# A change to a kernel

A Trainium2 kernel in Tile. Each change is traced through the code before it is run; then its result is given, and at the end why.

## The inputs

From the reference program:

~~~python
D_MODEL = 1024
BATCH = 1
SEQ = 256
DEPTH = 1
N_MIXERS = 2
EPS = 1e-6
ATT_Q_HEADS = 16
ATT_KV_HEADS = 4
ATT_GROUP = ATT_Q_HEADS // ATT_KV_HEADS
ATT_HEAD_DIM = 64
WINDOW = 128
ATT_BLOCK = 128
REL_BUCKETS = 32
REL_MAX_DIST = 128
RET_HEADS = 4
RET_QK_DIM = D_MODEL // RET_HEADS
RET_V_DIM = 2 * RET_QK_DIM
RET_CHUNK = 128
ROPE_BASE = 10000.0
FFN_HIDDEN = -(-8 * D_MODEL // (3 * 256)) * 256
DEPTH_2 = 2
GRID_W = 64
CTX_LEN = 256
LN_EPS = 1e-5
HEAD_DIM = 64
N_HEADS_A = D_MODEL // (2 * HEAD_DIM)
V_DIM = 2 * HEAD_DIM
QK_W = N_HEADS_A * 2 * HEAD_DIM
V_W = N_HEADS_A * V_DIM
ATTN_OUT = V_W
ATTN_SCALE = HEAD_DIM ** -0.5
Q_BLOCK = 128
ROPE_AXIS_PAIRS = HEAD_DIM // 4
CHUNK = 128
SGU_GROUPS = 4
SGU_W = D_MODEL // 2
SGU_GC = SGU_W // SGU_GROUPS
AB_IN = 2 * QK_W + V_W + 2 * SGU_W
AB_OUT = ATTN_OUT + SGU_W
AB_SPLITS = [QK_W, 2 * QK_W, 2 * QK_W + V_W, 2 * QK_W + V_W + SGU_W]
POOL_WINDOWS = (2, 4, 8, 16)
N_POOL_GROUPS = len(POOL_WINDOWS)
P_HEADS = 8
def setup_inputs(seed=0):
    out = dict(first_inputs(seed))
    for name, value in second_inputs(seed + 1).items():
        if name != "x":
            out[name + "_2"] = value
    return out
def setup_inputs(seed=0):
    import zlib
    import numpy as np
    out = dict(_drawn_inputs(seed))
    spreads = {}
    factors = {'att_sink': 64.0,
     'mix_norm_pre': 3.535,
     'mix_norm_post': 2.702,
     'ffn_norm_post': 3.246,
     'ada_b_2': 2.995,
     'diff_lam_2': 5.476,
     'diff_norm_g_2': 23.652,
     'sgu_ln_g_2': 22.225,
     'sgu_ln_b_2': 45.488,
     'sgu_b_2': 7.431,
     'pool_scale_2': 4.878}
    for name, (base, spread) in spreads.items():
        noise = np.random.default_rng([zlib.crc32(name.encode()), seed]).standard_normal(out[name].shape)
        drawn = base * np.exp(spread * noise) if base else spread * noise
        out[name] = __import__('jax').numpy.asarray(drawn.astype(out[name].dtype))
    for name, factor in factors.items():
        out[name] = (out[name] * factor).astype(out[name].dtype)
    return out
~~~

## The kernel

This version passes the check below. Parts that the changes do not touch are left out, as marked.

~~~python
import math
from contextlib import ExitStack
import numpy as np
import concourse.bass as bass
import concourse.tile as tile
from concourse import mybir
from concourse._compat import with_exitstack
F32 = mybir.dt.float32
F32R = mybir.dt.float32r
F16 = mybir.dt.float16
I32 = mybir.dt.int32
U32 = mybir.dt.uint32
AF = mybir.ActivationFunctionType
OP = mybir.AluOpType
AX = mybir.AxisListType.X
P = 128
D = 1024
KD = 8
NTOK = 256
FFT = 22
# ... lines 21 to 24 left out
NEG = -3.0e38
GSC = 16384.0
PAIRS = [(a, 16 // (a + 1)) for a in range(16)]
NCAND = sum(n for _, n in PAIRS)
C_MPRE, C_MPOST, C_FPRE, C_FPOST = 0, 8, 16, 24
C_AB1, C_AB2 = 32, 80
# ... lines 31 to 35 left out
@with_exitstack
def tile_two_blocks(ctx: ExitStack, tc: tile.TileContext, t: dict, taps=None):
    nc = tc.nc
# ... lines 39 to 52 stand in the diff
    p_dr = ctx.enter_context(tc.tile_pool(name="dr", bufs=1, space=bass.MemoryType.DRAM))
    def tap(name, src, view=None):
        if name in taps:
            nc.sync.dma_start(out=taps[name] if view is None else view(taps[name]), in_=src)
    def tap_acc(name, acc):
        if name in taps:
            for i in range(4):
                y = s1(512)
                nc.vector.tensor_copy(out=y, in_=acc[i])
                tap(name, y, lambda a, i=i: a[i // 2 * P:i // 2 * P + P, i % 2 * 512:i % 2 * 512 + 512])
    def mm(shape):
        n = int(np.prod(shape[1:]))
        b = ps_mm.tile([P, 512], F32, tag="mm", name="mm")
        v = b[:, 0:n]
        if len(shape) == 3:
            v = v.rearrange("p (a b) -> p a b", b=shape[2])
        return v
    def acc_tile():
        return [mm([P, 512]) for _ in range(4)]
    def t4(n=1024, dt=F32):
        b = p_t4.tile([P, 1024], F32, tag="t4", name="t4")
        if dt != F32:
            b = b.bitcast(dt)
        return b[:, 0:n]
# ... lines 77 to 81 left out
    def big(dt=F32):
        return p_big.tile([P, 4096], dt, tag="big", name="big")
    def big_T(dt, n=16):
        b = big(dt).rearrange("p (k n) -> p k n", n=NTOK)
# ... lines 86 to 92 stand in the diff
    nc.sync.dma_start(out=c_row, in_=t["c"].partition_broadcast(P))
    nc.sync.dma_start(out=cols, in_=t["cols"])
    nc.sync.dma_start(out=kst, in_=t["kst"])
# ... lines 96 to 111 left out
    def load(src, shape=None):
        r = p_raw.tile([P, 1024], F32, tag="raw", name="raw")
        v = r if shape is None else r.rearrange(shape[0], **shape[1])
        nc.sync.dma_start(out=v, in_=src)
        return r
    def split(r, lo_eng=None):
        hi = p_hi.tile([P, 1024], F32R, tag="hi", name="hi")
        lo = p_lo.tile([P, 1024], F32R, tag="lo", name="lo")
        nc.scalar.activation(out=hi, in_=r, func=AF.Copy)
        (lo_eng or nc.vector).tensor_tensor(out=lo, in0=r, in1=hi.bitcast(F32), op=OP.subtract)
        return hi, lo
    def hilo(src, hi, lo, lo_eng=None):
        nc.scalar.activation(out=hi, in_=src, func=AF.Copy)
        (lo_eng or nc.vector).tensor_tensor(out=lo, in0=src, in1=hi.bitcast(F32), op=OP.subtract)
    def mm3(out, pairs):
        n = len(pairs)
        for i, (sh, sl, mh, ml) in enumerate(pairs):
# ... lines 129 to 131 left out
    def gemm_t(out, wh, wl, hT):
        wh = wh.rearrange("p (k c) -> p k c", c=P)
        wl = wl.rearrange("p (k c) -> p k c", c=P)
        mm3(out, [(wh[:, k, :], wl[:, k, :], hT[0][:, k, :], hT[1][:, k, :]) for k in range(KD)])
    def gemm_n(acc, sT, wh, wl, first, last):
        sh, sl = sT
        for hf in range(2):
            o = acc[hf * 2:hf * 2 + 2]
            w = [slice(c * 512, c * 512 + 512) for c in range(2)]
            tk = slice(hf * P, hf * P + P)
            for c in range(2):
                nc.tensor.matmul(o[c], lhsT=sh[:, tk], rhs=wh[:, w[c]], start=first, stop=False)
            for c in range(2):
                nc.tensor.matmul(o[c], lhsT=sh[:, tk], rhs=wl[:, w[c]], start=False, stop=False)
            for c in range(2):
                nc.tensor.matmul(o[c], lhsT=sl[:, tk], rhs=wh[:, w[c]], start=False, stop=last)
    def silu_row(row):
        nc.scalar.activation(out=row, in_=row, func=AF.Silu)
        return row
    mods = [const.tile([P, 48], F32, name=f"mod{i}") for i in range(4)]
    def ada(w, row, mod, bcol, chunks):
        for j in chunks:
            r = load(w[j])
            nc.vector.scalar_tensor_tensor(out=r, in0=r, scalar=1.0, in1=row, op0=OP.mult, op1=OP.mult,
                                           accum_out=mod[:, j:j + 1])
            if j % 8 == 7:
                s = slice(j - 7, j + 1)
                nc.vector.tensor_tensor(out=mod[:, s], in0=mod[:, s], in1=cols[:, bcol + j - 7:bcol + j + 1],
                                        op=OP.add)
            yield
    pending = []
    def pump(n):
        while n > 0 and pending:
            try:
                next(pending[0])
                n -= 1
            except StopIteration:
                pending.pop(0)
    def drain():
        pump(10 ** 6)
    def row_of(col8):
        out = t4()
        for q in range(2):
            b = mm([P, 4, P])
            for i in range(4):
                nc.tensor.matmul(b[:, i, :], lhsT=col8[:, q * 4 + i:q * 4 + i + 1].to_broadcast([P, P]), rhs=ident,
                                 start=True, stop=True)
            nc.scalar.activation(out=out[:, q * 512:q * 512 + 512], in_=b.rearrange("p a b -> p (a b)"), func=AF.Copy)
        return out
    def row_dma(src):
        r = t4()
        nc.sync.dma_start(out=r, in_=src.partition_broadcast(P))
        return r
    def cmul(a, b):
        o = p_sm.tile([P, 8], F32, tag="c8", name="c8")
        nc.vector.tensor_tensor(out=o, in0=a, in1=b, op=OP.mult)
        return o
    def fold(sc, sh, g=None, b=None):
        s = p_sm.tile([P, 8], F32, tag="c8", name="c8")
        if g is None:
            nc.vector.tensor_scalar(out=s, in0=sc, scalar1=1.0, scalar2=None, op0=OP.add)
            return s, sh
        nc.vector.scalar_tensor_tensor(out=s, in0=sc, scalar=1.0, in1=g, op0=OP.add, op1=OP.mult)
        if b is None:
            return s, sh
        o = p_sm.tile([P, 8], F32, tag="c8", name="c8")
        nc.vector.scalar_tensor_tensor(out=o, in0=sc, scalar=1.0, in1=b, op0=OP.add, op1=OP.mult)
        nc.vector.tensor_tensor(out=o, in0=o, in1=sh, op=OP.add)
        return s, o
    def to_T(src, sc, sh, dst, tapname=None):
        for q in range(4):
            b = mm([P, 2, NTOK])
            for i in range(2):
                dc = q * 2 + i
                for hf in range(2):
                    nc.tensor.transpose(b[:, i, hf * P:hf * P + P], src[:, hf, dc * P:dc * P + P], ident)
            f = s1(512).rearrange("p (a b) -> p a b", b=NTOK)
            for i in range(2):
                dc = q * 2 + i
                nc.vector.tensor_scalar(out=f[:, i, :], in0=b[:, i, :], scalar1=sc[:, dc:dc + 1],
                                        scalar2=sh[:, dc:dc + 1], op0=OP.mult, op1=OP.add)
            if tapname:
                tap(tapname, f, lambda a, q=q: a[:, q * 2:q * 2 + 2, :])
            s = slice(q * 2, q * 2 + 2)
            hilo(f, dst[0][:, s, :], dst[1][:, s, :])
        return dst
# ... lines 218 to 225 stand in the diff
            nc.scalar.activation(out=s1(512), in_=chunks[i], func=AF.Square, accum_out=ss[:, i:i + 1])
        s4 = ss.rearrange("p (a b) -> p a b", b=2)
        r = sm(2)
        nc.vector.tensor_tensor(out=r, in0=s4[:, :, 0], in1=s4[:, :, 1], op=OP.add)
        rsqrt(r, r, EPS, 1.0 / D)
        return r
    def chunks_of(x):
        return [x[:, i // 2, (i % 2) * 512:(i % 2) * 512 + 512] for i in range(4)]
    def rms_nat(src, dst):
        r = rms_scale(chunks_of(src))
# ... lines 236 to 242 stand in the diff
            tmp = s1(512)
# ... lines 244 to 250 stand in the diff
                tmp = s1(512)
                nc.vector.tensor_tensor(out=tmp, in0=acc[i], in1=grow[:, (i % 2) * 512:(i % 2) * 512 + 512], op=OP.mult)
                nc.vector.scalar_tensor_tensor(out=xc[i], in0=xc[i], scalar=ALPHA, in1=tmp, op0=OP.mult, op1=OP.add)
            mv = ln_stats(X[:, hf, :])
            nc.vector.tensor_scalar(out=n_out[:, hf, :], in0=X[:, hf, :], scalar1=mv[0], scalar2=mv[1],
                                    op0=OP.subtract, op1=OP.mult)
        for hf in range(2):
            tmp = t4()
            nc.gpsimd.tensor_tensor(out=tmp, in0=n_out[:, hf, :], in1=lgrow, op=OP.mult)
            nc.gpsimd.tensor_tensor(out=X[:, hf, :], in0=tmp, in1=lbrow, op=OP.add)
    def ln_stats(src):
        n = src.shape[-1]
        k = n // 512
        st = p_sm.tile([P, 2, 6], F32, tag="st", name="st")
        for i in range(k):
            nc.vector.bn_stats(out=st[:, i, :], in_=src[:, i * 512:i * 512 + 512])
# ... lines 267 to 271 left out
    crow = silu_row(c_row)
    mod1 = mods[0]
    for _ in ada(t["ada1"], crow, mod1, C_AB1, range(0, 16)):
        pass
    rb = const.tile([32, 16], F32, name="rb")
    nc.sync.dma_start(out=rb, in_=t["rel_bias"])
    oh = t4(512)
    nc.sync.dma_start(out=oh[0:32, :], in_=t["relhot"][0:32, :])
    msk = t4(512)
    nc.sync.dma_start(out=msk[0:16, :], in_=t["relhot"][32:48, :])
    b = mm([P, 512])
    nc.tensor.matmul(b[0:16, :], lhsT=rb, rhs=oh[0:32, :], start=True, stop=True)
    nc.vector.tensor_tensor(out=msk[0:16, :], in0=b[0:16, :], in1=msk[0:16, :], op=OP.add)
    btab = p_dr.tile([16, 512], F32, name="btab")
    nc.sync.dma_start(out=btab, in_=msk[0:16, :])
    biases = [big()[:, 0:8 * 384].rearrange("p (h k) -> p h k", k=384) for _ in range(2)]
    bt = btab[:, :]
    for i in range(2):
        nc.sync.dma_start(out=biases[i], in_=bass.AP(tensor=bt.tensor, offset=bt.offset + 8 * i * 512,
# ... lines 291 to 300 stand in the diff
    kT = B2[:, 2048:2560].rearrange("p (j n) -> p j n", n=NTOK)
    vR = B2[:, 2560:3072].rearrange("p (s c) -> p s c", c=NTOK)
    kv = B2[:, 3072:4096].rearrange("p (s c) -> p s c", c=512)
    acc = [mm([P, 512]) for _ in range(2)]
    for k2 in range(4):
        wh, wl = split(load(t["att_kv"][k2]))
        for kk in range(2):
            k = k2 * 2 + kk
            w = slice(kk * 512, kk * 512 + 512)
            for hf in range(2):
                o = acc[hf]
                tk = slice(hf * P, hf * P + P)
                nc.tensor.matmul(o, lhsT=hT[0][:, k, tk], rhs=wh[:, w], start=(k == 0), stop=False)
                nc.tensor.matmul(o, lhsT=hT[0][:, k, tk], rhs=wl[:, w], start=False, stop=False)
                nc.tensor.matmul(o, lhsT=hT[1][:, k, tk], rhs=wh[:, w], start=False, stop=(k == 7))
    for hf in range(2):
        nc.scalar.activation(out=kv[:, hf, :], in_=acc[hf], func=AF.Copy)
    b = mm([P, 2, NTOK])
    for j in range(2):
        for hf in range(2):
            nc.tensor.matmul(b[:, j, (1 - hf) * P:(2 - hf) * P], lhsT=kv[:, hf, j * P:j * P + P], rhs=rev,
                             start=True, stop=True)
    nc.scalar.activation(out=kT, in_=b, func=AF.Copy)
    b = mm([P, 2, NTOK])
# ... lines 325 to 331 stand in the diff
        nc.scalar.activation(out=qT[:, j, :], in_=b, func=AF.Copy, scale=0.125)
    oTh, oTl = big_T(F32R, 8)
    pT_all = big()
    pT_buf = [pT_all[:, 512 * i:512 * i + 512].rearrange("p (s q) -> p s q", q=NTOK) for i in range(8)]
    st = {}
    def a_scores(u):
# ... lines 338 to 340 left out
        pr = slice(64 * par, 64 * par + 64)
        sk = sink[:, head:head + 1]
        b = mm([P, 2, NTOK])
        for hf in range(2):
            nc.tensor.matmul(b[:, hf, :], lhsT=qT[pr, j, hf * P:hf * P + P], rhs=kT[pr, kt, :], start=True, stop=True)
        lg = s1(512).rearrange("p (s q) -> p s q", q=NTOK)
        for hf in range(2):
# ... lines 348 to 354 left out
        for hf in range(2):
# ... lines 356 to 361 left out
        for hf in range(2):
# ... lines 363 to 365 left out
    def a_transpose(u):
        lg = st.pop(("p", u))
        b = mm([P, 2, NTOK])
# ... lines 369 to 372 left out
        nc.scalar.activation(out=pT, in_=b, func=AF.Copy)
        st["t", u] = pT
    def a_values(u):
        j, par = divmod(u, 2)
        pT = st.pop(("t", u))
        if par == 0:
            st["o", j] = mm([P, NTOK])
        o = st["o", j]
        kvh = 2 * (j // 4) + par
        for s in range(2):
            nc.tensor.matmul(o[64 * par:64 * par + 64, :], lhsT=vR[:, s, kvh * 64:kvh * 64 + 64], rhs=pT[:, s, :],
# ... lines 384 to 392 stand in the diff
            a_values(u - 3)
        pump(1)
    acc = acc_tile()
    for k in range(8):
        wh, wl = split(load(t["att_o"][k]))
        gemm_n(acc, (oTh[:, k, :], oTl[:, k, :]), wh, wl, k == 0, k == 7)
# ... lines 399 to 410 stand in the diff
    c2_row = CB[:, 2048:3072]
    cc_row = CB[:, 3072:4096]
    nc.sync.dma_start(out=c2_row, in_=t["c_2"].partition_broadcast(P))
    crow2 = silu_row(c2_row)
    nc.sync.dma_start(out=cc_row, in_=t["c_ctx"].partition_broadcast(P))
    ccrow = silu_row(cc_row)
    mod2, mod3, modc = mods[1], mods[2], mods[3]
    pending.append(ada(t["ada2"][0], crow2, mod2, C_AB2, range(0, 16)))
    pending.append(ada(t["ada2"][0], ccrow, modc, C_AB2, range(0, 16)))
    pending.append(ada(t["ada2"][0], crow2, mod2, C_AB2, range(16, 48)))
    uh, ul = big_T(F32R)[0], big_T(F32R)[0]
    uh2, ul2 = big_T(F32R, 8)
    uT = [(uh[:, j, :], ul[:, j, :]) if j < 16 else (uh2[:, j - 16, :], ul2[:, j - 16, :]) for j in range(FFT)]
    for j in range(FFT):
        b = mm([P, 2, NTOK])
        for s in range(2):
            wh, wl = split(load(t["ffn_in"][s * FFT + j]))
            gemm_t(b[:, s, :], wh, wl, hT)
        a = s1()
        nc.scalar.activation(out=a, in_=b[:, 0, :], func=AF.Silu)
# ... lines 431 to 447 stand in the diff
    to_T(cx, sc, sh, cT)
    sc, sh = fold(mod2[:, 8:16], mod2[:, 0:8])
    hT = to_T(X, sc, sh, hT_tiles(), "ab_hx")
    lamv = t4(256)
# ... lines 452 to 461 left out
    QB = big()
    qT = QB[:, 0:2048].rearrange("p (h n) -> p h n", n=NTOK)
    gv = QB[:, 2048:3072].rearrange("p (s c) -> p s c", c=512)
    gu = QB[:, 3072:4096].rearrange("p (s c) -> p s c", c=512)
    kT = big().rearrange("p (h n) -> p h n", n=512)
    vA = big().rearrange("p (s c) -> p s c", c=D)
    rpi = 0
    def rope_T(o, hf, dst):
        nonlocal rpi
        x3 = o.rearrange("p (g z f) -> p g z f", z=2, f=32)
        a, bb = x3[:, :, 0, :], x3[:, :, 1, :]
        cs = cosT[:, hf, 0:32].unsqueeze(1).to_broadcast([P, 8, 32])
        sn = sinT[:, hf, 0:32].unsqueeze(1).to_broadcast([P, 8, 32])
        r = rp[rpi % 2]
        rpi += 1
        r3 = r.rearrange("p (g z f) -> p g z f", z=2, f=32)
        tb = s1(512).rearrange("p (z g f) -> p z g f", z=2, f=32)
        nc.vector.tensor_tensor(out=tb[:, 0], in0=bb, in1=sn, op=OP.mult)
        nc.vector.tensor_tensor(out=tb[:, 1], in0=a, in1=sn, op=OP.mult)
        nc.vector.tensor_tensor(out=r3[:, :, 0, :], in0=a, in1=cs, op=OP.mult)
# ... lines 482 to 485 left out
    def nat_T(r, dst):
        bt = mm([P, 4, P])
# ... lines 488 to 502 stand in the diff
                w = slice(kk * 512, kk * 512 + 512)
                for (s, hf, o) in srcs:
                    tk = slice(hf * P, hf * P + P)
# ... lines 506 to 511 stand in the diff
                rope_T(o4[hf], hf, qT[:, q4:q4 + 4, hf * P:hf * P + P])
        elif gidx < 4:
            for hf in range(2):
                rope_T(o4[hf], hf, kT[:, q4:q4 + 4, 256 + hf * P:256 + hf * P + P])
            for hf in range(2):
                r = rp[2 + hf]
                nc.scalar.activation(out=r, in_=o4[2 + hf], func=AF.Copy)
                nat_T(r, kT[:, q4:q4 + 4, hf * P:hf * P + P])
        elif gidx < 6:
            for i in range(4):
                nc.scalar.activation(out=vA[:, (i + 2) % 4, gidx % 2 * 512:gidx % 2 * 512 + 512], in_=o4[i],
                                     func=AF.Copy)
# ... lines 524 to 536 stand in the diff
                                op1=OP.mult)
        nc.gpsimd.tensor_tensor(out=gv[:, hf, :], in0=gv[:, hf, :], in1=lg_row[:, 0:512], op=OP.mult)
        nc.gpsimd.tensor_tensor(out=gv[:, hf, :], in0=gv[:, hf, :], in1=lg_row[:, 512:1024], op=OP.add)
        b = mm([P, 4, P])
        for g in range(4):
            nc.tensor.matmul(b[:, g, :], lhsT=sws[:, g, :], rhs=gv[:, hf, g * P:g * P + P], start=True, stop=True)
        for g in range(4):
            nc.vector.scalar_tensor_tensor(out=gu[:, hf, g * P:g * P + P], in0=b[:, g, :],
                                           scalar=cols[:, C_SGUB + g:C_SGUB + g + 1],
                                           in1=gu[:, hf, g * P:g * P + P], op0=OP.add, op1=OP.mult)
    for g2 in range(2):
        b = mm([P, 2, NTOK])
        for i in range(2):
# ... lines 550 to 557 stand in the diff
        h, hf = divmod(u, 2)
        dn = sm(2)
        e2 = t4()
        e = [e2[:, 0:512], e2[:, 512:1024]]
        for m in range(2):
            b = mm([P, 512])
            pr = slice(64 * m, 64 * m + 64)
# ... lines 565 to 575 left out
    def d_transpose(u):
        p = st.pop(("p", u))
        bt = mm([P, 4, P])
        for s in range(4):
            nc.tensor.transpose(bt[:, s, :], p[:, s * P:s * P + P], ident)
        aT = rp[u % 4].rearrange("p (s q) -> p s q", q=P)
        nc.scalar.activation(out=aT, in_=bt, func=AF.Copy)
        st["t", u] = aT
    def d_values(u):
        h, hf = divmod(u, 2)
        aT = st.pop(("t", u))
        if hf == 0:
            st["o", h] = mm([P, 2, P])
# ... lines 589 to 604 left out
    def d_out(h):
        on = st.pop(("n", h))
        b = mm([P, NTOK])
        for z in range(2):
# ... lines 609 to 618 stand in the diff
            d_values(u - 3)
        if u >= 5 and u % 2 == 1 and (u - 5) // 2 < 8:
            d_out((u - 5) // 2)
# ... lines 622 to 653 stand in the diff
            g = e2 // 8
            b = mm([P, 2, NTOK])
            for i in range(2):
                wh, wl = split(load(t["u"][li, e2 * 2 + i]), lo_eng)
# ... lines 658 to 677 stand in the diff
            ti4 = tif.rearrange("p (h z) k -> p h z k", z=2)
            nc.vector.tensor_scalar(out=ti4[:, :, 0, :], in0=ti4[:, :, 0, :], scalar1=float(P), scalar2=None,
# ... lines 680 to 683 left out
            for a in range(9):
                for (dst, src, eng) in ((cs, tv4, nc.vector), (ci, ti4, nc.gpsimd)):
                    if a < 8:
                        n = PAIRS[a][1]
                        eng.tensor_tensor(out=dst[:, :, off:off + n], in0=src[:, :, 1, 0:n],
                                          in1=src[:, :, 0, a:a + 1].to_broadcast([P, 16, n]), op=OP.add)
                    else:
                        n = 8
                        eng.tensor_tensor(out=dst[:, :, off:off + n], in0=src[:, :, 0, 8:16],
# ... lines 693 to 700 stand in the diff
                nc.vector.max_index(out=bp[:, h, 0:8], in_max=bs[:, h, 0:8], in_values=s)
                nc.vector.match_replace(out=s, in_to_replace=bs[:, h, 0:8], in_values=s, imm_value=NEG)
                nc.vector.max(out=bs[:, h, 8:16], in_=s)
                nc.vector.max_index(out=bp[:, h, 8:16], in_max=bs[:, h, 8:16], in_values=s)
                if h % 2 == 1:
                    yield
            bpf = qh_flat[:, 2560:2816].rearrange("p (h k) -> p h k", k=16)
            nc.vector.tensor_copy(out=bpf, in_=bp)
            idx = qh_flat[:, 2816:3072].rearrange("p (h k) -> p h k", k=16)
            for h in range(16):
# ... lines 711 to 716 left out
                if h % 2 == 1:
                    yield
            ii = bp.rearrange("p h k -> p (h k)")
            iu = ti.rearrange("p r k -> p (r k)")
# ... lines 721 to 726 left out
            nc.vector.tensor_tensor(out=gt, in0=bs, in1=bs[:, :, 0:1].to_broadcast([P, 16, 16]), op=OP.subtract)
# ... lines 728 to 733 left out
            yield
# ... lines 735 to 752 left out
        def g_block(c, n0):
            sl = slice(n0, n0 + 8)
            def v(q):
                return pk16[:, q, sl].rearrange("p (a n) -> p a n", n=4).unsqueeze(2)
            o = t4(2048, F16)
            o2 = o[:, 0:1024].rearrange("p (a i n) -> p a i n", a=2, n=4)
            o1 = o[:, 1024:1536].rearrange("p (a i n) -> p a i n", a=2, n=4)
            oh_ = o[:, 1536:2048].rearrange("p (a i n) -> p a i n", a=2, n=4)
            nc.vector.tensor_tensor(out=o2, in0=v(1).to_broadcast([P, 2, P, 4]),
                                    in1=iota4.unsqueeze(1).to_broadcast([P, 2, P, 4]), op=OP.is_equal)
            nc.vector.tensor_tensor(out=o1, in0=v(0).to_broadcast([P, 2, 64, 4]),
                                    in1=iota4[:, c * 64:c * 64 + 64, :].unsqueeze(1).to_broadcast([P, 2, 64, 4]),
                                    op=OP.is_equal)
            nc.vector.tensor_tensor(out=oh_, in0=o1, in1=v(2).to_broadcast([P, 2, 64, 4]), op=OP.mult)
            nc.vector.tensor_tensor(out=o1, in0=o1, in1=v(3).to_broadcast([P, 2, 64, 4]), op=OP.mult)
            ol_ = o1
            b = mm([P, 8, 64])
            for n in range(8):
                a, m = divmod(n, 4)
                nc.tensor.matmul(b[:, n, :], lhsT=o2[:, a, :, m], rhs=oh_[:, a, :, m], start=True, stop=False)
                nc.tensor.matmul(b[:, n, :], lhsT=o2[:, a, :, m], rhs=ol_[:, a, :, m], start=False, stop=True)
            for gg in range(4):
                ag = grp(c * 4 + gg)[:, :, sl]
                nc.vector.scalar_tensor_tensor(out=ag, in0=b[:, :, gg * 16:gg * 16 + 16].rearrange("p n i -> p i n"),
                                               scalar=1.0 / GSC, in1=ag, op0=OP.mult, op1=OP.mult)
        acc = None
        def v_pair(e2):
            g = e2 // 8
            o = (e2 % 8) * 2
            w = grp(g)[:, o:o + 2, :]
            wh = s1(512, F32R).rearrange("p (a n) -> p a n", n=NTOK)
            wl = s1(512, F32R).rearrange("p (a n) -> p a n", n=NTOK)
            hilo(w, wh, wl)
# ... lines 786 to 838 stand in the diff
    z = PB[:, 2048:4096].rearrange("p (s d) -> p s d", s=2)
    mTh, mTl = big_T(F32R, 8)
    gTh, gTl = big_T(F32R, 8)
    acc = acc_tile()
    for k in range(8):
        wh, wl = split(load(t["pool_in"][k]))
        gemm_n(acc, (hT[0][:, k, :], hT[1][:, k, :]), wh, wl, k == 0, k == 7)
    for zc, ac in zip(chunks_of(z), acc):
        nc.scalar.activation(out=zc, in_=ac, func=AF.Copy)
    for k in range(8):
        b = mm([P, NTOK])
# ... lines 850 to 852 left out
        hilo(b, mTh[:, k, :], mTl[:, k, :])
    for q in range(2):
        wh, wl = split(load(t["pool_grp"][q]))
        wh = wh.rearrange("p (g k e) -> p g k e", k=2, e=NTOK)
        wl = wl.rearrange("p (g k e) -> p g k e", k=2, e=NTOK)
        for gg in range(2):
            g = q * 2 + gg
            for et in range(2):
                b = mm([P, NTOK])
                es = slice(et * P, et * P + P)
                mm3(b, [(wh[:, gg, k, es], wl[:, gg, k, es], mTh[:, g * 2 + k, :], mTl[:, g * 2 + k, :])
# ... lines 864 to 868 left out
                hilo(f, gTh[:, j, :], gTl[:, j, :])
    acc = acc_tile()
    for k in range(8):
# ... lines 872 to 878 stand in the diff
    n = np.abs(rel)
    nf = np.maximum(n, 1).astype(np.float32)
# ... lines 881 to 883 left out
def _shape_constants():
# ... lines 885 to 888 left out
    row = np.repeat(np.arange(4, dtype=f), 64)
    col = np.tile(np.arange(64, dtype=f), 4)
    inv = (10000.0 ** (-np.arange(16, dtype=f) / f(16))).astype(f)
    ang = np.concatenate([row[:, None] * inv, col[:, None] * inv], axis=-1).astype(f)
# ... lines 893 to 907 left out
    band = band.reshape(4, 2, P, NTOK).transpose(2, 1, 0, 3)
    iota = np.tile(np.repeat(np.arange(P), 4).astype(f), (P, 1))
    return {"iota": iota, "kst": kst, "relhot": relhot, "band": band}
def _layout(i):
    def tT(w, n):
        return w.reshape(KD, P, n, P).transpose(2, 1, 0, 3).reshape(n, P, 1024)
    def colv(v):
        return v.reshape(-1, P).T
    out = dict(_shape_constants())
    out["x"] = i["x"][0]
    out["c"], out["c_2"], out["c_ctx"] = i["c"], i["c_2"], i["c_ctx_2"][None]
    out["ctx"] = i["ctx_2"][0]
# ... lines 920 to 924 left out
    out["ada1"] = i["ada_w"][0].T.reshape(48, P, D)
    out["ada2"] = i["ada_w_2"].transpose(0, 2, 1).reshape(2, 48, P, D)
    order = [(2 * kt + par) * 4 + g for kt in range(2) for g in range(4) for par in range(2)]
    wqkv = i["att_w_qkv"][0]
    out["att_q"] = tT(wqkv[:, :1024].reshape(D, 16, 64)[:, order].reshape(D, 1024), 8)
    out["att_kv"] = wqkv[:, 1024:].reshape(4, 2, P, 512).transpose(0, 2, 1, 3).reshape(4, P, 1024)
    out["att_o"] = i["att_w_o"][0].reshape(16, 64, D)[order].reshape(8, P, D)
    out["ffn_in"] = tT(i["ffn_w_in"][0], 2 * FFT)
    out["ffn_out"] = i["ffn_w_out"][0].reshape(FFT, P, D)
    out["ab_in"] = i["ab_w_in_2"][0].reshape(4, 2, P, 8, 512).transpose(3, 0, 2, 1, 4).reshape(8, 4, P, 1024)
    out["ab_out"] = i["ab_w_out_2"][0].reshape(12, P, D)
    out["diff_lam"] = i["diff_lam_2"].reshape(1, 256)
    out["sgu_ln"] = np.concatenate([i["sgu_ln_g_2"], i["sgu_ln_b_2"]], axis=1)
    out["sgu_w"] = i["sgu_w_2"][0].transpose(2, 0, 1)
    out["ln_g"] = i["ln_g_2"].reshape(4, D)
    out["ln_b"] = i["ln_b_2"].reshape(4, D)
    out["pool_in"] = i["pool_w_in_2"][0].reshape(8, P, D)
# ... lines 942 to 948 stand in the diff
def kernel(**inputs):
    import concourse.bacc as bacc
    from concourse.bass_utils import run_bass_kernel_spmd
# ... lines 952 to 956 left out
    t["out"] = nc.dram_tensor("out_0_dram", (NTOK, D), F32, kind="ExternalOutput").ap()
# ... lines 958 to 960 left out
    return r.results[0]["out_0_dram"].reshape(1, NTOK, D)
~~~

## The check

Each version is built for the chip and then run in the instruction-level simulator with its race detector on. The run must end, and the outputs must be finite and agree with the reference within bounds. A version can fail by a data race, a semaphore race, a deadlock, NaN or inf, wrong values, a read of memory that it has not written, or a refusal by the build. The simulator fills memory that was never written with NaN and refuses most reads of bytes that still belong to an earlier tile. Tile gives a tile its slot at its first write; tiles of one tag take their slots in the order in which the code first writes them, while other ready work may be reordered; a deadlock over slots is found when the kernel is built. The race detector takes semaphore waits and drains, with what follows from them, as order. Queue order serves between TensorE's matmuls and transposes, except in the row-tile case below; on another engine it does not order a compute instruction's write after an earlier compute instruction's read, whatever the distance. It also counts as data races, when nothing orders them, two engines on one PSUM bank and 32-partition quadrant, reads included; two matmuls from different row tiles of one tiling mode into one bank and quadrant; and two Pool instructions in which different Q7 cores both read or both write the same 16 partitions, the cores being counted from each operand's start partition. A wait on an engine's compute instruction covers its earlier compute instructions. Most reads of SBUF or PSUM bytes last written under another tensor's name are refused, padding included.

## Change 1, to the kernel above

~~~diff
--- before.py
+++ after.py
@@ -39,14 +39,12 @@
     ctx.enter_context(nc.allow_non_contiguous_dma(reason="bias table and small rows"))
     taps = taps or {}
     const = ctx.enter_context(tc.tile_pool(name="const", bufs=1))
-    p_x = ctx.enter_context(tc.tile_pool(name="px", bufs=1))
-    p_nat = ctx.enter_context(tc.tile_pool(name="nat", bufs=1))
     p_t4 = ctx.enter_context(tc.tile_pool(name="t4", bufs=5))
     p_raw = ctx.enter_context(tc.tile_pool(name="raw", bufs=4))
     p_hi = ctx.enter_context(tc.tile_pool(name="hi", bufs=3))
     p_lo = ctx.enter_context(tc.tile_pool(name="lo", bufs=3))
     p_h = ctx.enter_context(tc.tile_pool(name="hT", bufs=1))
-    p_big = ctx.enter_context(tc.tile_pool(name="big", bufs=6))
+    p_big = ctx.enter_context(tc.tile_pool(name="big", bufs=7))
     p_s1 = ctx.enter_context(tc.tile_pool(name="s1", bufs=5))
     p_sm = ctx.enter_context(tc.tile_pool(name="sm", bufs=16))
     ps_mm = ctx.enter_context(tc.tile_pool(name="mm", bufs=8, space=bass.MemoryType.PSUM))
@@ -86,7 +84,9 @@
         return [b[:, i * n:(i + 1) * n, :] for i in range(16 // n)]
     cols = const.tile([P, NCOLS], F32, name="cols")
     kst = const.tile([P, NK], F32, name="kst")
-    X = p_x.tile([P, 2, D], F32, name="X")
+    xn = big().rearrange("p (z s d) -> p z s d", z=2, s=2)
+    X, N = xn[:, 0], xn[:, 1]
+    xspill = p_dr.tile([NTOK, D], F32, name="xspill")
     nc.sync.dma_start(out=X[:, 0, :], in_=t["x"][0:P, :])
     nc.sync.dma_start(out=X[:, 1, :], in_=t["x"][P:2 * P, :])
     c_row = t4()
@@ -218,8 +218,6 @@
     def hT_tiles():
         return (p_h.tile([P, KD, NTOK], F32R, tag="hTh", name="hTh"),
                 p_h.tile([P, KD, NTOK], F32R, tag="hTl", name="hTl"))
-    def nat():
-        return p_nat.tile([P, 2, D], F32, tag="nat", name="nat")
     def rms_scale(chunks):
         ss = sm(4)
         for i in range(4):
@@ -236,7 +234,7 @@
         for hf in range(2):
             nc.vector.tensor_scalar(out=dst[:, hf, :], in0=src[:, hf, :], scalar1=r[:, hf:hf + 1], scalar2=None,
                                     op0=OP.mult)
-    def rms_residual(acc, row):
+    def rms_residual(acc, row, X):
         r = rms_scale(acc)
         xc = chunks_of(X)
         for i in range(4):
@@ -244,7 +242,7 @@
             nc.vector.scalar_tensor_tensor(out=tmp, in0=acc[i], scalar=r[:, i // 2:i // 2 + 1],
                                            in1=row[:, (i % 2) * 512:(i % 2) * 512 + 512], op0=OP.mult, op1=OP.mult)
             nc.vector.tensor_tensor(out=xc[i], in0=xc[i], in1=tmp, op=OP.add)
-    def layer_norm_residual(acc, grow, lgrow, lbrow, n_out):
+    def layer_norm_residual(acc, grow, lgrow, lbrow, X, n_out):
         xc = chunks_of(X)
         for hf in range(2):
             for i in (hf * 2, hf * 2 + 1):
@@ -291,10 +289,9 @@
                                                      ap=[[1, P], [512, 8], [1, 384]]))
     sink = const.tile([P, 16], F32, name="sink")
     nc.sync.dma_start(out=sink, in_=t["sink"].partition_broadcast(P))
-    n1 = nat()
-    rms_nat(X, n1)
+    rms_nat(X, N)
     s1c, b1c = fold(mod1[:, 8:16], mod1[:, 0:8], cols[:, C_MPRE:C_MPRE + 8])
-    hT = to_T(n1, s1c, b1c, hT_tiles(), "h1")
+    hT = to_T(N, s1c, b1c, hT_tiles(), "h1")
     pending.append(ada(t["ada1"], crow, mod1, C_AB1, range(16, 48)))
     B2 = big()
     qT = B2[:, 0:2048].rearrange("p (j n) -> p j n", n=NTOK)
@@ -325,7 +322,7 @@
     for hf in range(2):
         nc.tensor.matmul(b[:, 1 - hf, :], lhsT=rev, rhs=kv[:, hf, 256:512], start=True, stop=True)
     nc.scalar.activation(out=vR, in_=b, func=AF.Copy)
-    for j in range(8):
+    def q_tile(j):
         wh, wl = split(load(t["att_q"][j]))
         b = mm([P, NTOK])
         gemm_t(b, wh, wl, hT)
@@ -384,9 +381,12 @@
                              start=(s == 0), stop=(s == 1))
         if par == 1:
             hilo(st.pop(("o", j)), oTh[:, j, :], oTl[:, j, :])
+    q_tile(0)
     for u in range(16 + 3):
         if u < 16:
             a_scores(u)
+        if u % 2 == 0 and u // 2 + 1 < 8:
+            q_tile(u // 2 + 1)
         if 0 <= u - 2 < 16:
             a_transpose(u - 2)
         if 0 <= u - 3 < 16:
@@ -399,12 +399,11 @@
         pump(1)
     drain()
     prow = row_of(cmul(mod1[:, 16:24], cols[:, C_MPOST:C_MPOST + 8]))
-    rms_residual(acc, prow)
+    rms_residual(acc, prow, X)
     tap("x1a", X, lambda a: a.rearrange("(s p) d -> p s d", p=P))
-    n1 = nat()
-    rms_nat(X, n1)
+    rms_nat(X, N)
     s2c, b2c = fold(mod1[:, 32:40], mod1[:, 24:32], cols[:, C_FPRE:C_FPRE + 8])
-    hT = to_T(n1, s2c, b2c, hT_tiles())
+    hT = to_T(N, s2c, b2c, hT_tiles())
     cT = big_T(F32R, 8)
     CB = big()
     rp = [CB[:, 512 * i:512 + 512 * i] for i in range(4)]
@@ -431,17 +430,16 @@
         u = s1()
         nc.vector.tensor_tensor(out=u, in0=a, in1=b[:, 1, :], op=OP.mult)
         hilo(u, uT[j][0], uT[j][1])
-        pump(2)
+        pump(1)
     acc = acc_tile()
     for k in range(FFT):
         wh, wl = split(load(t["ffn_out"][k]))
         gemm_n(acc, uT[k], wh, wl, k == 0, k == FFT - 1)
         pump(1)
-    drain()
     prow = row_of(cmul(mod1[:, 40:48], cols[:, C_FPOST:C_FPOST + 8]))
-    rms_residual(acc, prow)
+    rms_residual(acc, prow, X)
     tap("block1", X, lambda a: a.rearrange("(s p) d -> p s d", p=P))
-    cx = nat()
+    cx = N
     for hf in range(2):
         nc.sync.dma_start(out=cx[:, hf, :], in_=t["ctx"][hf * P:hf * P + P, :])
     sc, sh = fold(modc[:, 8:16], modc[:, 0:8])
@@ -488,15 +486,19 @@
         for i in range(4):
             nc.tensor.transpose(bt[:, i, :], r[:, i * P:i * P + P], ident)
         nc.scalar.activation(out=dst, in_=bt, func=AF.Copy)
-    pending.append(ada(t["ada2"][1], crow2, mod3, C_AB2 + 48, range(0, 48)))
-    for gidx in range(8):
+    pending.append(ada(t["ada2"][1], crow2, mod3, C_AB2 + 48, range(0, 16)))
+    def crow_next():
+        row = row_dma(t["c_2"])
+        silu_row(row)
+        yield from ada(t["ada2"][1], row, mod3, C_AB2 + 48, range(16, 48))
+    def ab_group(gidx):
         kvg = 2 <= gidx < 6
         o4 = [mm([P, 512]) for _ in range(4 if kvg else 2)]
         srcs = [(hT, 0, o4[0]), (hT, 1, o4[1])]
         if kvg:
             srcs += [(cT, 0, o4[2]), (cT, 1, o4[3])]
         for k2 in range(4):
-            pump(2)
+            pump(1)
             wh, wl = split(load(t["ab_in"][gidx, k2]))
             for kk in range(2):
                 k = k2 * 2 + kk
@@ -506,6 +508,8 @@
                     nc.tensor.matmul(o, lhsT=s[0][:, k, tk], rhs=wh[:, w], start=(k == 0), stop=False)
                     nc.tensor.matmul(o, lhsT=s[0][:, k, tk], rhs=wl[:, w], start=False, stop=False)
                     nc.tensor.matmul(o, lhsT=s[1][:, k, tk], rhs=wh[:, w], start=False, stop=(k == 7))
+            if k2 < 3:
+                yield
         q4 = gidx % 2 * 4
         if gidx < 2:
             for hf in range(2):
@@ -524,13 +528,19 @@
         else:
             for hf in range(2):
                 nc.scalar.activation(out=(gu if gidx == 6 else gv)[:, hf, :], in_=o4[hf], func=AF.Gelu_apprx_tanh)
-    drain()
-    catBl = big_T(F32R)[0]
-    catBh = big_T(F32R)[0]
+        yield
     sws = t4(512).rearrange("p (g c) -> p g c", c=P)
     nc.sync.dma_start(out=sws, in_=t["sgu_w"])
     lg_row = t4(1024)
     nc.sync.dma_start(out=lg_row, in_=t["sgu_ln"].partition_broadcast(P))
+    c1 = big_T(F32R)[0]
+    cat = {}
+    for i in range(4):
+        cat[i] = (c1[:, i, :], c1[:, 8 + i, :])
+        cat[8 + i] = (c1[:, 4 + i, :], c1[:, 12 + i, :])
+    for gidx in (6, 7, 0):
+        for _ in ab_group(gidx):
+            pass
     for hf in range(2):
         mu, rs = ln_stats(gv[:, hf, :])
         nc.vector.tensor_scalar(out=gv[:, hf, :], in0=gv[:, hf, :], scalar1=mu, scalar2=rs, op0=OP.subtract,
@@ -550,8 +560,11 @@
             g = g2 * 2 + i
             for hf in range(2):
                 nc.tensor.transpose(b[:, i, hf * P:hf * P + P], gu[:, hf, g * P:g * P + P], ident)
-        s = slice(8 + g2 * 2, 10 + g2 * 2)
-        hilo(b, catBh[:, s, :], catBl[:, s, :])
+        s = slice(4 + g2 * 2, 6 + g2 * 2)
+        hilo(b, c1[:, s, :], c1[:, 8 + s.start:8 + s.stop, :])
+    for gidx in (2, 4):
+        for _ in ab_group(gidx):
+            pass
     dng = p_sm.tile([P, 1], F32, tag="dng", name="dng", bufs=1)
     nc.vector.tensor_scalar(out=dng, in0=cols[:, C_DNG:C_DNG + 1], scalar1=1.0 - LAM_INIT, scalar2=None, op0=OP.mult)
     def d_scores(u):
@@ -609,10 +622,19 @@
             nc.tensor.transpose(b[:, z * P:z * P + P], on[:, z * P:z * P + P], ident)
         f = s1()
         nc.vector.tensor_scalar(out=f, in0=b, scalar1=dng, scalar2=None, op0=OP.mult)
-        hilo(f, catBh[:, h, :], catBl[:, h, :])
+        hilo(f, cat[h][0], cat[h][1])
+    rest = (x for gidx in (1, 3, 5) for x in ab_group(gidx))
     for u in range(16 + 6):
+        if u == 7:
+            for _ in rest:
+                pass
+            c2 = big_T(F32R)[0]
+            for i in range(4):
+                cat[4 + i] = (c2[:, i, :], c2[:, 4 + i, :])
         if u < 16:
             d_scores(u)
+        for _ in range(2):
+            next(rest, None)
         if 0 <= u - 2 < 16:
             d_transpose(u - 2)
         if 0 <= u - 3 < 16:
@@ -622,32 +644,22 @@
     acc = acc_tile()
     for k in range(12):
         wh, wl = split(load(t["ab_out"][k]))
-        gemm_n(acc, (catBh[:, k, :], catBl[:, k, :]), wh, wl, k == 0, k == 11)
+        gemm_n(acc, cat[k], wh, wl, k == 0, k == 11)
     tap_acc("ab_y", acc)
     def ln_rows(i, j):
         return row_dma(t["ln_g"][2 * i + j:2 * i + j + 1, :]), row_dma(t["ln_b"][2 * i + j:2 * i + j + 1, :])
-    def peer(li, hT):
+    def peer(li, hT, ada_next):
         A = {}
-        for g in range(4):
-            A[g] = big()
         qh = big().rearrange("p (g n) -> p g n", n=NTOK)
         scr = big()
         sc_ = scr.rearrange("p (s g k) -> p s g k", g=16, k=P)
-        keys = nat().rearrange("p s (g k) -> p (s g) k", k=P)
-        nc.sync.dma_start(out=keys, in_=t["keys"][li])
-        for j in range(16):
-            wh, wl = split(load(t["wq"][li, j]))
-            b = mm([P, NTOK])
-            gemm_t(b, wh, wl, hT)
-            nc.scalar.activation(out=qh[:, j, :], in_=b, func=AF.Copy)
-        for hf in range(2):
-            for g4 in range(4):
-                b = mm([P, 4, P])
-                for i in range(4):
-                    g = g4 * 4 + i
-                    nc.tensor.matmul(b[:, i, :], lhsT=qh[:, g, hf * P:hf * P + P], rhs=keys[:, g, :],
-                                     start=True, stop=True)
-                nc.scalar.activation(out=sc_[:, hf, g4 * 4:g4 * 4 + 4, :], in_=b, func=AF.Copy)
+        for g in range(4):
+            A[g] = big()
+        keys = []
+        for i in range(2):
+            kt_ = t4()
+            nc.sync.dma_start(out=kt_, in_=t["keys"][li][:, i * 1024:i * 1024 + 1024])
+            keys.append(kt_.rearrange("p (g k) -> p g k", k=P))
         def grp(g):
             return A[g].rearrange("p (i n) -> p i n", n=NTOK)
         def a_pair(e2, lo_eng=None):
@@ -658,20 +670,30 @@
                 gemm_t(b[:, i, :], wh, wl, hT)
             o = (e2 % 8) * 2
             nc.scalar.activation(out=grp(g)[:, o:o + 2, :], in_=b, func=AF.Gelu_apprx_tanh)
-        tops = nat().rearrange("p s d -> p (s d)")
-        tv = tops[:, 0:512].rearrange("p (r k) -> p r k", k=16)
-        ti = tops[:, 512:1024].bitcast(U32).rearrange("p (r k) -> p r k", k=16)
+        top_t = t4()
+        tv = top_t[:, 0:512].rearrange("p (r k) -> p r k", k=16)
+        ti = top_t[:, 512:1024].bitcast(U32).rearrange("p (r k) -> p r k", k=16)
+        tops = t4()
+        def q_group(g):
+            wh, wl = split(load(t["wq"][li, g]))
+            b = mm([P, NTOK])
+            gemm_t(b, wh, wl, hT)
+            nc.scalar.activation(out=qh[:, g, :], in_=b, func=AF.Copy)
+        def s_group(g):
+            b = mm([P, 2, P])
+            for hf in range(2):
+                nc.tensor.matmul(b[:, hf, :], lhsT=qh[:, g, hf * P:hf * P + P], rhs=keys[g // 8][:, g % 8, :],
+                                 start=True, stop=True)
+            nc.scalar.activation(out=sc_[:, :, g, :], in_=b, func=AF.Copy)
+            for hf in range(2):
+                s = sc_[:, hf, g, :]
+                r = hf * 16 + g
+                nc.vector.max(out=tv[:, r, 0:8], in_=s)
+                nc.vector.max_index(out=ti[:, r, 0:8], in_max=tv[:, r, 0:8], in_values=s)
+                nc.vector.match_replace(out=s, in_to_replace=tv[:, r, 0:8], in_values=s, imm_value=NEG)
+                nc.vector.max(out=tv[:, r, 8:16], in_=s)
+                nc.vector.max_index(out=ti[:, r, 8:16], in_max=tv[:, r, 8:16], in_values=s)
         def topk_steps():
-            for hf in range(2):
-                for g in range(16):
-                    s = sc_[:, hf, g, :]
-                    r = hf * 16 + g
-                    nc.vector.max(out=tv[:, r, 0:8], in_=s)
-                    nc.vector.max_index(out=ti[:, r, 0:8], in_max=tv[:, r, 0:8], in_values=s)
-                    nc.vector.match_replace(out=s, in_to_replace=tv[:, r, 0:8], in_values=s, imm_value=NEG)
-                    nc.vector.max(out=tv[:, r, 8:16], in_=s)
-                    nc.vector.max_index(out=ti[:, r, 8:16], in_max=tv[:, r, 8:16], in_values=s)
-                    yield
             tif = qh_flat[:, 0:512].rearrange("p (r k) -> p r k", k=16)
             nc.vector.tensor_copy(out=tif, in_=ti)
             tv4 = tv.rearrange("p (h z) k -> p h z k", z=2)
@@ -693,8 +715,8 @@
                                           in1=src[:, :, 1, 0:1].to_broadcast([P, 16, n]), op=OP.add)
                 off += n
             yield
-            bs = tops[:, 1024:1280].rearrange("p (h k) -> p h k", k=16)
-            bp = tops[:, 1280:1536].bitcast(U32).rearrange("p (h k) -> p h k", k=16)
+            bs = tops[:, 0:256].rearrange("p (h k) -> p h k", k=16)
+            bp = tops[:, 256:512].bitcast(U32).rearrange("p (h k) -> p h k", k=16)
             for h in range(16):
                 s = cs[:, h, :]
                 nc.vector.max(out=bs[:, h, 0:8], in_=s)
@@ -786,53 +808,69 @@
             for i in range(2):
                 vh, vl = split(load(t["v"][li, e2 * 2 + i]))
                 gemm_n(acc, (wh[:, i, :], wl[:, i, :]), vh, vl, e2 == 0 and i == 0, e2 == 63 and i == 1)
+        for g in range(17):
+            if g < 16:
+                q_group(g)
+            if g > 0:
+                s_group(g - 1)
         steps = topk_steps()
         for e2 in range(32):
-            a_pair(e2, nc.gpsimd if e2 < 18 else None)
-            for _ in range(2):
-                next(steps, None)
+            a_pair(e2)
+            next(steps, None)
         for _ in steps:
             pass
-        A[4], A[5] = big(), big()
-        for i in range(16):
+        for g in range(4, 7):
+            A[g] = big()
+        blocks = [0]
+        def g_run(c, upto):
+            while blocks[0] < upto:
+                g_block(c, blocks[0] * 8)
+                blocks[0] += 1
+        for i in range(24):
             a_pair(32 + i)
-            g_block(0, i * 16)
-            g_block(0, i * 16 + 8)
+            g_run(0, (i + 1) * 32 // 24)
         acc = acc_tile()
-        for q in range(2):
-            for i in range(8):
-                v_pair(q * 8 + i)
-            A[6 + q] = big()
-            for i in range(8):
-                a_pair(48 + q * 8 + i)
-        for i in range(16):
-            v_pair(16 + i)
-            g_block(1, i * 16)
-            g_block(1, i * 16 + 8)
+        for i in range(8):
+            v_pair(i)
+        A[7] = big()
+        for i in range(8):
+            a_pair(56 + i)
+        blocks[0] = 0
+        for i in range(24):
+            v_pair(8 + i)
+            g_run(1, (i + 1) * 32 // 24)
+        if ada_next is not None:
+            pending.append(ada_next())
         for i in range(32):
             v_pair(32 + i)
+            pump(1)
+        drain()
         return acc
     p_pk = ctx.enter_context(tc.tile_pool(name="pk", bufs=1))
-    def layer_tail(li, acc, mod):
+    def layer_tail(li, acc, mod, xn, ada_next=None):
+        X, n = xn[:, 0], xn[:, 1]
         g, b = ln_rows(li, 0)
         grow = row_of(mod[:, 16:24])
-        n = nat()
-        layer_norm_residual(acc, grow, g, b, n)
+        layer_norm_residual(acc, grow, g, b, X, n)
         o = li * 16
         sc, sh = fold(mod[:, 32:40], mod[:, 24:32], cols[:, C_LNG + o:C_LNG + o + 8], cols[:, C_LNB + o:C_LNB + o + 8])
         hT = to_T(n, sc, sh, hT_tiles(), f"peer_h{li}")
-        acc = peer(li, hT)
+        nc.sync.dma_start(out=xspill.rearrange("(s p) d -> p s d", p=P), in_=X)
+        acc = peer(li, hT, ada_next)
         tap_acc(f"peer_f{li}", acc)
+        xn = big().rearrange("p (z s d) -> p z s d", z=2, s=2)
+        X, n = xn[:, 0], xn[:, 1]
+        nc.sync.dma_start(out=X, in_=xspill.rearrange("(s p) d -> p s d", p=P))
         g, b = ln_rows(li, 1)
         grow = row_of(mod[:, 40:48])
-        n = nat()
-        layer_norm_residual(acc, grow, g, b, n)
-        return n
-    n = layer_tail(0, acc, mod2)
+        layer_norm_residual(acc, grow, g, b, X, n)
+        return xn
+    xn = layer_tail(0, acc, mod2, xn, crow_next)
+    X, N = xn[:, 0], xn[:, 1]
     o = C_LNG + 8
     ob_ = C_LNB + 8
     sc, sh = fold(mod3[:, 8:16], mod3[:, 0:8], cols[:, o:o + 8], cols[:, ob_:ob_ + 8])
-    hT = to_T(n, sc, sh, hT_tiles(), "pl_h")
+    hT = to_T(N, sc, sh, hT_tiles(), "pl_h")
     PB = big()
     band = PB[:, 0:2048].rearrange("p (s g n) -> p s g n", g=4, n=NTOK)
     nc.sync.dma_start(out=band, in_=t["band"])
@@ -872,7 +910,7 @@
         wh, wl = split(load(t["pool_out"][k]))
         gemm_n(acc, (gTh[:, k, :], gTl[:, k, :]), wh, wl, k == 0, k == 7)
     tap_acc("pl_y", acc)
-    layer_tail(1, acc, mod3)
+    X = layer_tail(1, acc, mod3, xn)[:, 0]
     for hf in range(2):
         nc.sync.dma_start(out=t["out"][hf * P:hf * P + P, :], in_=X[:, hf, :])
 def _t5_bucket(rel):
@@ -942,7 +980,7 @@
     out["pool_grp"] = i["pool_w_grp_2"][0].reshape(2, 2, 2, P, 256).transpose(0, 3, 1, 2, 4).reshape(2, P, 1024)
     out["pool_out"] = i["pool_w_out_2"][0].reshape(8, P, D)
     out["wq"] = np.stack([tT(w, 16) for w in i["peer_wq_2"]])
-    out["keys"] = i["peer_keys_2"].reshape(2, 16, P, P).transpose(0, 3, 1, 2)
+    out["keys"] = i["peer_keys_2"].reshape(2, 16, P, P).transpose(0, 3, 1, 2).reshape(2, P, 2048)
     out["u"] = i["peer_u_2"].reshape(2, P, P, KD, P).transpose(0, 1, 4, 3, 2).reshape(2, P, P, 1024)
     out["v"] = i["peer_v_2"].reshape(2, P, P, D)
     return {k: np.ascontiguousarray(v) for k, v in out.items()}
~~~

### Trace

1. The hunks, in order:
- Pools: `px` and `nat` go, `big` goes from 6 to 7 buffers.
- X and N become halves of one `big` tile, `xn`; `xspill` is a new DRAM tile.
- `nat()` goes; `rms_residual` and `layer_norm_residual` take X.
- Block 1: `rms_nat` writes N; `q_tile(j)` is interleaved with `a_scores`.
- FFN: `pump(2)` becomes `pump(1)`; the `drain()` after `ffn_out` goes; `cx = N`.
- `ab_in` becomes generator `ab_group`, with `pump(1)` per k2. The second-layer `ada` is cut to range(0, 16), and `crow_next` takes 16 to 47. The `drain()` goes.
- Order of groups: 6, 7, 0, then 2, 4, then 1, 3, 5 inside the d loop. `catBh/catBl` become `c1`, `c2` and `cat`.
- `peer`: keys and top-k move to `t4`, top-k runs per group, A[4..6] are taken together, and `ada_next` is pumped in the last 32 `v_pair`s.
- `layer_tail`: X spills to DRAM and returns in a new `big`. The keys layout is flattened on the host.

2. Space. Removed per partition: X 2·1024·4 = 8192 bytes and nat 8192. Added: one big slot, 4096·4 = 16384. The SBUF sum is unchanged.

3. New views of `xn`: `z=2, s=2` leaves d = 1024, so X and N are [P, 2, 1024]. X is written by two DMAs and N by `rms_nat` before `to_T` reads it. Both names are parts of one tile, so no name is stale.

4. `q_tile` order: tile 0 precedes the loop, and u = 0, 2, ..., 12 produce tiles 1 to 7. The printed `a_values` uses `j, par = divmod(u, 2)`. If scores use the same division, u = 2 needs tile 1 (made at u = 0) and u = 14 needs tile 7 (made at u = 12). The scores line is left out, but qT's producers precede under that division.

5. Big slots in block 1: xn, two biases, B2, the oT tile and pT_all make 6. In the FFN: xn, CB, uh, ul and the uh2/ul2 tile make 5. In the ab phase: xn, cT, CB, QB, c1, kT and vA make exactly 7. `c2` is made at u = 7, after `rest` is exhausted, so cT's readers (groups 2 to 5) are all behind it. Its first write is `d_out(4)` at u = 13. This fits.

6. Do the head tiles exist in time? Group 1 gives q heads 4 to 7, group 3 the k heads, group 5 the v heads. Head 4 enters `d_scores` at u = 8, and `rest` ends by u = 7. Closed.

7. Does the interleave disturb `rp`? `d_transpose` writes `aT = rp[u % 4]`, and the next iteration's `d_values` takes it. Each group gives four yields, and the loop takes two per iteration. Group 1's tail falls at u = 1, group 3's at u = 3, group 5's at u = 5. At u = 2, `d_transpose(0)` writes rp[0]. At u = 3 the order is `d_scores(3)`, then two `next(rest)`, then `d_transpose(1)`, then `d_values(0)`. Group 3's tail calls `rope_T` twice, `r = rp[rpi % 2]`, which covers rp[0] and rp[1], and then writes rp[2] and rp[3]. So aT(0) is overwritten by rotated keys before its reader. Both are views of CB, so program order is kept: no race, but head 0, tokens 0 to 127, takes finite wrong weights. A fault, if the kernel gets as far as running.

8. PSUM during that interleave: group 3 or 5 holds 4 banks, the value accumulator 1, and a transient 1 or so. That is under 8.

9. Is every ada chunk produced before its reader now that two drains are gone? Queued before the FFN: 16 (mod2) + 16 (modc) + 32 (mod2) = 64. The FFN pumps 22 + 22 = 44. A StopIteration does not use up a count. The first 32 chunks are done, so the folds of modc and mod2[:, 0:16] have their values; 12 of the last 32 are done, 20 remain.

10. Then `ada(t["ada2"][1], crow2, mod3, ...range(0, 16))` joins: 36 remain. `ab_group` pumps once for each of 4 k2 over 8 groups, 32 in all. It finishes the 20 of mod2 and 12 of mod3. Four chunks, j = 12 to 15, stay pending. The printed d loop and `ab_out` loop contain no pump; the middles of some d functions are left out, and in the old version everything was drained before they ran.

11. When do those four run? In `peer(0)`, after `pending.append(ada_next())`, at the last `v_pair` loop's `pump(1)`. Each multiplies `in1=row` with row = crow2 = `CB[:, 2048:3072]`. mod3 is complete before its own fold, so the values would be right. But CB, a `big` tile, now has a reader near the end of `peer(0)`, and its slot is held until then.

12. Big slots in `peer(0)` with CB held. xn is spilled and N transposed, so its slot frees. qh, scr, A[0] to A[3] and CB make 7: full, and it works. After the top-k steps qh and scr free, and A[4], A[5] take them at `a_pair(32)` and `a_pair(40)`. `a_pair(48)` (i = 16) first writes A[6]. Live then: CB, A[0..5] = 7. Nothing is free.

13. Can any holder free first through reordering? A[0] frees after `v_pair(7)`, whose matmuls go to `acc = acc_tile()`. Those four mm tiles are first written after the mm tiles of `a_pair(48)` to `a_pair(55)` and the interleaved `g_block`s. Each stuck a_pair bank waits for its Gelu copy into A[6]. Eight stuck a_pairs alone fill all 8 banks, so acc gets none, and first writes of a tag keep code order. A[1] to A[5] are read later still, and CB frees only after pumps that follow `v_pair(32)`. The circle is closed: A[6] waits for A[0] or CB, and both wait for work behind A[6].

14. A[7] needs no separate count, as it comes after this point. The spill and reload of X go through one DRAM tile whose write and read Tile sees.

15. Weighing: the overwritten rp[0] of step 7 would give wrong values at run time. The slot cycle of steps 10 to 13 rests on 44 + 32 = 76 pumps against 80 chunks and is met earlier, when slots are assigned at build. The forecast is a deadlock over the `big` slots.

Verdict before the run: it deadlocks (chance of passing: 3 in 100).

### Result

The version deadlocked.

~~~text
DeadlockException: Deadlock detected!
Tile big_8494 (needed by I-10094, InstActivation from kernel.py::672) is waiting for a slot of tag 'big' (without tag= or offset=, a tile's tag is its name) of pool 'big' (bufs=7); all of that tag's slots are held by big_1386, big_5589, big_5590, big_5591, big_5592, big_8492, big_8493.
Tile t4_11834 (needed by I-11835, InstTensorTensor from kernel.py::783) is waiting for a slot of tag 't4' (without tag= or offset=, a tile's tag is its name) of pool 't4' (bufs=5); all of that tag's slots are held by t4_10763, t4_10789, t4_11676, t4_11742, t4_11808.
Tile mm_10768 (needed by I-10769, InstMatmult from kernel.py::794) is waiting for a slot of tag 'mm' (without tag= or offset=, a tile's tag is its name) of pool 'mm' (bufs=8); all of that tag's slots are held by mm_10033, mm_10121, mm_10235, mm_10323, mm_10411, mm_10525, mm_10613, mm_10701.
Tile hi_10883 (needed by I-10885, InstActivation from kernel.py::120) is waiting for a slot of tag 'hi' (without tag= or offset=, a tile's tag is its name) of pool 'hi' (bufs=3); all of that tag's slots are held by hi_10825, hi_10843, hi_10865.
Tile raw_10961 (needed by I-10962, InstDMACopy from kernel.py::115) is waiting for a slot of tag 'raw' (without tag= or offset=, a tile's tag is its name) of pool 'raw' (bufs=4); all of that tag's slots are held by raw_10881, raw_10903, raw_10921, raw_10943.
If the tiles on a line above must be live at the same time, raise bufs= for their tag or give some of them another tag.
  line 996, in kernel: with tile.TileContext(nc) as tc:
~~~

## Trying a fix

Steps 10 to 13 found it: big_8494 is A[6], big_1386 likely CB, big_5589 to big_5592 and big_8492, big_8493 the other A tiles; the eight mm tiles are stuck `a_pair` banks. CB's last reads must precede `peer`. Step 7's overwritten `rp[0]` needs mending too.

~~~diff
--- before.py
+++ after.py
@@ -634,5 +634,5 @@
         if u < 16:
             d_scores(u)
-        for _ in range(2):
+        for _ in range(4 if u < 2 else 2):
             next(rest, None)
         if 0 <= u - 2 < 16:
@@ -643,4 +643,5 @@
             d_out((u - 5) // 2)
     acc = acc_tile()
+    drain()
     for k in range(12):
         wh, wl = split(load(t["ab_out"][k]))
~~~

The drain runs the last four chunks before `ab_out`, so CB frees and A[6] gets the seventh slot; A[7] later takes A[0]'s. Four steps at u = 0 and 1 end group 3's `rp` writes before `d_transpose(0)`; group 5 writes only vA. PSUM still holds four group banks plus transients. The open risk is a fault in the unexecuted rest: the X reload, `crow_next` with its t4 row, or left-out lines. A pass is more likely than not. Chance of passing: 82 in 100.

The patched version passed the check.

The patched version passed; it was not run on a chip. With all 80 chunks finished before `ab_out`, the build gets past A[6], and the outputs agree with the reference. The patch cures the fault. It gives up the overlap of four chunks with later work, and the even spread of groups 1, 3 and 5: the last group step now falls at u = 3. The try says that CB's last reads must precede `peer`, which is stricter than needed: to break this circle it is enough that they stand ahead of `a_pair(48)`, whose copy needs the slot for A[6]. Neither hunk was run alone, so the run does not show step 7's overwrite by itself. The printed code shows no other place to mend.

## Why change 1 failed

The deciding rules are Tile's: tiles of one tag are first written in code order, and each slot stays held until its tile's last access, read or write. A deferred generator puts the reads of its `row` argument wherever it is pumped. Before the change, `pump(2)` and the `drain()` after the `ab_in` loop ended the reads of `crow2` before the d loop used `rp` in CB for the last time, so CB held no slot in `peer`.

On a chip. The build stops while the instructions are being ordered, so no program exists and nothing reaches a chip.

The trace in hindsight. The forecast was right, by the right cause. Steps 9 to 13 decided it, and they hold. The failed build settles that `xn` gave up its slot and that no earlier phase stopped it. Step 13 spoke of `acc`; the message shows a `g_block` bank as the first `mm` waiter, in the same circle. Step 13 did not say why the four chunks could not be moved ahead: each begins with `load(w[j])`, which takes a `raw` tile, and the message shows an earlier `raw` tile already waiting, so in code order theirs stand behind it. Step 4 rested on left-out score lines, and steps 8 and 10 partly on unprinted parts of the d functions. Step 7's fault holds on recount, but no run showed it: the build stopped first, and the patched version ends group 3's tail at u = 1, before `d_transpose(0)`.

To carry over. When a drain is removed or a pump rate is cut around deferred generators, count queued chunks against pumps, find where the remainder runs, and add every tile its arguments still read to the slot count of each phase in between.
